# A change to a kernel

A Trainium2 kernel in raw Bass. Each change is traced through the code before it is run; then its result is given, and at the end why.

## The inputs

From the reference program:

~~~python
D_MODEL = 1024
BATCH = 1
SEQ = 512
DEPTH = 2
A_HEADS = 4
A_DK = 64
A_DV = 64
B_HEADS = 8
B_GROUPS = 2
B_HPG = B_HEADS // B_GROUPS
B_DH = 64
C_HEADS = 4
C_DH = 64
MIX_WIDTH = A_HEADS * A_DV + B_HEADS * B_DH + C_HEADS * C_DH
D_FF = 4 * D_MODEL
ROPE_THETA = 500000.0
ROT_DIM = B_DH // 4
EPS = 1e-6
NEG_BIG = -1e30
POS_BIG = 1e30
TINY = 1e-30
HGRN_CHUNK = 64
CMP_BLOCK = 32
CMP_STRIDE = 16
CMP_HIDDEN = 128
SEL_BLOCK = 64
SEL_TOPK = 16
WINDOW = 512
NSA_QBLOCK = 64
FOX_QBLOCK = 128
IN_SPLIT = (
    A_HEADS * A_DK, A_HEADS * A_DK, A_HEADS * A_DV, A_HEADS * A_DV,
    B_HEADS * B_DH,
    B_GROUPS * B_DH, B_GROUPS * B_DH,
    B_GROUPS * B_DH, B_GROUPS * B_DH,
    B_GROUPS * B_DH, B_GROUPS * B_DH,
    3 * B_HEADS,
    C_HEADS * C_DH, C_HEADS * C_DH, C_HEADS * C_DH, C_HEADS,
)
IN_WIDTH = sum(IN_SPLIT)
GRID_W = 64
Q_BLOCK = 128
A_HEAD_DIM = 64
A_ROT = A_HEAD_DIM // 4
A_Q = A_HEADS * 2 * A_HEAD_DIM
A_K = A_HEADS * 2 * A_HEAD_DIM
B_NOPE = 64
def setup_inputs(seed=0):
    out = dict(first_inputs(seed))
    for name, value in second_inputs(seed + 1).items():
        if name != "x":
            out[name + "_2"] = value
    return out
def setup_inputs(seed=0):
    import zlib
    import numpy as np
    out = dict(_drawn_inputs(seed))
    spreads = {}
    factors = {'hgrn_lb_logits': 2.873,
     'hgrn_onorm_g': 4.092,
     'nsa_qn_g': 8.0,
     'nsa_kn_g': 8.0,
     'nsa_cmp_pos': 5.445,
     'fox_qn_g': 5.579,
     'fox_kn_g': 6.067,
     'fox_fb': 27.41,
     'even_lam_q1_2': 7.242,
     'even_lam_k1_2': 8.0,
     'even_lam_q2_2': 8.0,
     'even_lam_k2_2': 6.391,
     'even_subln_g_2': 33.202,
     'even_q_norm_g_2': 8.0,
     'even_w_uq_2': 2.927,
     'even_kv_norm_g_2': 8.0,
     'odd_rel_bias_2': 43.86,
     'b_router_group_2': 6.918,
     'b_router_expert_2': 20.98}
    for name, (base, spread) in spreads.items():
        noise = np.random.default_rng([zlib.crc32(name.encode()), seed]).standard_normal(out[name].shape)
        drawn = base * np.exp(spread * noise) if base else spread * noise
        out[name] = jnp.asarray(drawn.astype(out[name].dtype))
    for name, factor in factors.items():
        out[name] = (out[name] * factor).astype(out[name].dtype)
    return out
~~~

## The kernel

This version passes the check below. Parts that the changes do not touch are left out, as marked.

~~~python
import math
from contextlib import ExitStack
import concourse.bass as bass
from concourse import mybir
F32 = mybir.dt.float32
U32 = mybir.dt.uint32
ALU = mybir.AluOpType
ACT = mybir.ActivationFunctionType
AX = mybir.AxisListType
ADD, SUB, MUL, MAX, MIN = ALU.add, ALU.subtract, ALU.mult, ALU.max, ALU.min
NEG = -1e30
TINY = 1e-30
S, D = 512, 1024
CAP = 128
NBLK = (S - CAP + 127) // 128
ROWS = CAP + 128 * NBLK
NE = 32
BIG = 1 << 20
OFF = {}
_o = 0
for _n, _w in (("ident", 128), ("mask", 512), ("utri", 128), ("ustr", 128), ("ones", 128), ("hm", 1024),
               ("rope", 64), ("ropec", 16), ("cmadd", 128), ("cmmul", 128), ("tokid", 8)):
    OFF[_n] = (_o, _w)
    _o += _w
NCONST = _o
def constants():
    import numpy as np
    c = np.zeros((128, NCONST), np.float32)
    def at(name):
        o, w = OFF[name]
        return c[:, o:o + w]
    p = np.arange(128)
    at("ident")[:] = np.eye(128)
    at("mask")[:] = np.where(np.arange(512)[None, :] - 384 <= p[:, None], 0.0, NEG)
    at("utri")[:] = (p[:, None] <= p[None, :])
    at("ustr")[:] = (p[:, None] < p[None, :])
    at("ones")[:] = 1.0
    hm = at("hm").reshape(128, 8, 128)
    hm[:, 0] = np.eye(128)
    for i in range(7):
        L = 1 << i
        s, t = p[:, None], p[None, :]
        hm[:, 1 + i] = (s // (2 * L) == t // (2 * L)) & (s // L % 2 == 0) & (t // L % 2 == 1)
    c[:, OFF["hm"][0]:OFF["hm"][0] + 1024] = hm.reshape(128, 1024)
    inv = np.float32(500000.0) ** (-np.arange(0, 16, 2, dtype=np.float32) / np.float32(16))
    ang = np.arange(S, dtype=np.float32)[:, None] * inv[None, :].astype(np.float32)
    r = np.stack([np.cos(ang), np.sin(ang)], 1).reshape(4, 128, 16).transpose(1, 0, 2)
# ... lines 48 to 61 left out
    return {"c_main": c, "c_rope2": np.ascontiguousarray(r2.reshape(128, 128).astype(np.float32)),
            "c_eio": np.tile(np.arange(32, dtype=np.float32)[None, :], (128, 1)),
            "c_big": np.full((ROWS, NE), BIG, np.uint32)}
class Sem:
    def __init__(self, handle):
        self.h, self.n = handle, 0
    def add(self, k):
        self.n += k
        return (self, self.n)
class Queue:
    def __init__(self, prog, name, chained):
        self.prog, self.name, self.chained = prog, name, chained
        self.sem = prog.sem("q_" + name)
        self.eng = {"pe": prog.nc.tensor, "dve": prog.nc.vector, "act": prog.nc.scalar,
                    "pool": prog.nc.gpsimd, "sp": prog.nc.sync}[name]
        self.seen = {}
    def wait(self, *deps):
        for sem, value in flat(deps):
            if self.seen.get(sem, 0) < value:
                self.seen[sem] = value
                self.eng.wait_ge(sem.h, value)
    def __call__(self, fn, *deps, chain=None):
        chain = self.chained if chain is None else chain
        self.wait(deps, self.last() if chain else ())
        tok = self.sem.add(1)
        fn(self.eng).then_inc(self.sem.h, 1)
        return tok
    def last(self):
        return (self.sem, self.sem.n)
    def dma(self, sem, fn, *deps):
        self.wait(deps)
        tok = sem.add(16)
        fn(self.eng).then_inc(sem.h, 16)
        return tok
def flat(x):
    if isinstance(x, tuple) and len(x) == 2 and isinstance(x[0], Sem):
        if x[1] > 0:
            yield x
        return
    for y in x:
        if y is not None:
            yield from flat(y)
class Ring:
    def __init__(self, bufs, free=()):
        self.bufs = bufs
        self.free = [free for _ in bufs]
        self.held = [False] * len(bufs)
        self.at = 0
    def take(self):
        for _ in self.bufs:
            i = self.at
            self.at = (self.at + 1) % len(self.bufs)
            if not self.held[i]:
                self.held[i] = True
                return i, self.bufs[i], self.free[i]
        raise RuntimeError("all held")
    def give(self, i, *toks):
        self.held[i] = False
        self.free[i] = toks
def run_lagged(units):
    live = []
    units = iter(units)
    more = True
    while more or live:
        if more:
            try:
                live.append(next(units))
            except StopIteration:
                more = False
        nxt = []
        for g in live:
            try:
                next(g)
                nxt.append(g)
            except StopIteration:
                pass
        live = nxt
class Program:
    def __init__(self, nc, ctx, A, out):
        self.nc, self.ctx, self.A, self.out = nc, ctx, A, out
        self.nsem = 0
        self.T = Queue(self, "pe", False)
        self.V = Queue(self, "dve", True)
        self.C = Queue(self, "act", True)
        self.G = Queue(self, "pool", True)
        self.Y = Queue(self, "sp", False)
        self.total = 52900
        self.mem = ctx.enter_context(nc.sbuf_tensor("mem", [128, self.total], F32))
        self.memu = ctx.enter_context(nc.sbuf_tensor("memu", [128, 160], U32))
        self.banks = Ring([ctx.enter_context(nc.psum_tensor(f"ps{i}", [128, 512], F32)) for i in range(8)])
        self.top = 0
    def sem(self, name):
        self.nsem += 1
        return Sem(self.ctx.enter_context(self.nc.semaphore(f"{name}_{self.nsem}")))
    def m(self, off, n, parts=128, p0=0):
        assert off + n <= self.total, (off, n)
        return self.mem[p0:p0 + parts, off:off + n]
    def alloc(self, n):
        o = self.top
        self.top += n
        assert self.top <= self.total, self.top
        return o
    def now(self):
        return (self.T.last(), self.V.last(), self.C.last(), self.G.last())
    def mm(self, out, pairs, *deps, start=True, stop=True, skip=False):
        def fn(e):
            n = len(pairs)
            for i, (a, b) in enumerate(pairs):
                r = e.matmul(out, a, b, start=(start and i == 0), stop=(stop and i == n - 1),
                             skip_group_check=skip)
            return r
        return self.T(fn, *deps)
    def tr(self, items, *deps):
        ident = self.ident
        def fn(e):
            for o, i in items:
                k = i.shape[0]
                r = e.transpose(o, i, ident[0:k, 0:k])
            return r
        return self.T(fn, *deps)
    def tt(self, out, a, b, op, *deps, q=None, **kw):
        return (q or self.V)(lambda e: e.tensor_tensor(out, a, b, op), *deps, **kw)
    def ts(self, out, a, s1, s2, op0, op1=None, *deps, q=None, **kw):
        if op1 is None:
            return (q or self.V)(lambda e: e.tensor_scalar(out, a, s1, None, op0), *deps, **kw)
        return (q or self.V)(lambda e: e.tensor_scalar(out, a, s1, s2, op0, op1), *deps, **kw)
    def stt(self, out, a, s, b, op0, op1, *deps, **kw):
        return self.V(lambda e: e.scalar_tensor_tensor(out, a, s, b, op0, op1), *deps, **kw)
    def act(self, out, a, f, *deps, chain=None, **kw):
        return self.C(lambda e: e.activation(out, a, f, **kw), *deps, chain=chain)
    def red(self, out, a, op, *deps, negate=False):
        return self.V(lambda e: e.tensor_reduce(out, a, AX.X, op, negate=negate), *deps)
    def rec(self, out, a, *deps):
        return self.V(lambda e: e.reciprocal(out, a), *deps)
    def rsqrt(self, x, scale, eps, *deps):
        a = self.ts(x, x, scale, eps, MUL, ADD, *deps)
        a = self.act(x, x, ACT.Sqrt, a)
        return self.rec(x, x, a)
    def copy(self, out, a, *deps, **kw):
        return self.V(lambda e: e.tensor_copy(out, a), *deps, **kw)
    def load(self, pairs, *deps, q=None, name="ld"):
        q = q or self.Y
        s = self.sem(name)
        for o, i in pairs:
            tok = q.dma(s, (lambda o, i: lambda e: e.dma_start(o, i))(o, i), *deps)
        return tok
    def wstart(self, chunks, slots):
        self.chunks, self.wnext, self.wuse = chunks, 0, 0
        self.wsem = {}
        self.wready = {}
        for s in slots:
            self.wissue(s, ())
    def wissue(self, slot, deps):
        if self.wnext >= len(self.chunks):
            return
        i = self.wnext
        self.wnext += 1
        if slot not in self.wsem:
            self.wsem[slot] = self.sem("w")
        for fn in self.chunks[i](self.m(slot, 4096)):
            tok = self.Y.dma(self.wsem[slot], fn, *deps)
        self.wready[i] = (slot, tok)
    def wtake(self):
        slot, tok = self.wready[self.wuse]
        self.wuse += 1
        return slot, self.m(slot, 4096), tok
    def wgive(self, slot, *deps, keep=True):
        if keep:
            self.wissue(slot, deps)
def dram_chunk(src, k, cols, parts=128):
    c0, n = cols
    def make(buf):
        dst = buf[0:parts, 0:k * n].rearrange("p (k n) -> p k n", k=k)
        s = src[:, c0:c0 + n].rearrange("(k p) n -> p k n", p=parts)
        return [lambda e: e.dma_start(dst, s)]
    return make
def bc(ap, axis, n):
    a = ap.unsqueeze(axis)
    sh = list(a.shape)
    sh[axis] = n
    return a.broadcast_to(sh)
def weight_chunks(A):
# ... lines 244 to 249 left out
        for which in range(2):
# ... lines 251 to 259 left out
    for c in range(0, 1952, 512):
        out.append(dram_chunk(w, 8, (c, min(512, 1952 - c))))
    def mla(buf):
        a = buf[:, 0:1536].rearrange("p (k n) -> p k n", k=2)
        return [lambda e: e.dma_start(a, A["even_w_uq_2"][0].rearrange("(k p) n -> p k n", p=128)),
                lambda e: e.dma_start(buf[:, 1536:2560], A["even_w_ukv_2"][0])]
    out.append(mla)
    for n in range(2):
# ... lines 268 to 275 left out
def moe(A, out, l):
    for e in range(NE):
        out.append(dram_chunk(A["w_gate_2"][l, e], 8, (0, 512)))
        out.append(dram_chunk(A["w_up_2"][l, e], 8, (0, 512)))
        out.append(dram_chunk(A["w_down_2"][l, e], 4, (0, 1024)))
def build(nc, A, out):
    ctx = ExitStack()
    with ctx:
        P = Program(nc, ctx, A, out)
        setup(P)
        for l in range(2):
            first_layer(P, l)
        for l in range(2):
            second_layer(P, l)
        finish(P)
def setup(P):
    A = P.A
    P.X = P.m(P.alloc(4096), 4096).rearrange("p (t n) -> p t n", t=4)
    P.HTo = P.alloc(4096)
    P.HT = P.m(P.HTo, 4096).rearrange("p (k n) -> p k n", k=8)
    P.slots = [P.alloc(4096) for _ in range(4)]
    co = P.alloc(NCONST)
    def const(name):
        o, w = OFF[name]
        return P.m(co + o, w)
    P.ident = const("ident")
    P.cmask, P.utri, P.ustr, P.ones = const("mask"), const("utri"), const("ustr"), const("ones")
    P.hm = const("hm").rearrange("p (l n) -> p l n", l=8)
    P.rope = const("rope").rearrange("p (t n) -> p t n", t=4)
    P.ropec = const("ropec")
    P.cmadd = const("cmadd").rearrange("p (t n) -> p t n", t=4)
    P.cmmul = const("cmmul").rearrange("p (t n) -> p t n", t=4)
    P.tokid = const("tokid")
    sm = P.alloc(1120)
    P.g = []
    n = 0
    def take(w):
        nonlocal n
        n += w
        return P.m(sm + n - w, w)
    pairs = [(P.m(co, NCONST), A["c_main"])]
    P.lg = take(4).rearrange("p (j l) -> p j l", j=2)
# ... lines 318 to 329 left out
    P.small = take(160)
    P.lbw = take(24)
    P.eps = take(4)
    assert n <= 1120
    xs = P.sem("x")
    for t in range(4):
        P.xload = P.Y.dma(xs, (lambda t: lambda e: e.dma_start(P.X[:, t, :], A["x"][0, 128 * t:128 * t + 128, :]))(t))
    P.cload = P.load(pairs)
    P.wstart(weight_chunks(A), P.slots)
    P.V(lambda e: e.memset(P.eps[:, 0:1], 0.0))
    P.L0 = P.top
    P.jA = P.m(P.L0, 0 + 512)
    P.V.wait(P.cload, P.xload)
    P.C.wait(P.cload, P.xload, P.V.last())
    P.T.wait(P.cload, P.xload)
    P.G.wait(P.cload, P.xload)
    w = P.lbw[:, 0:4].rearrange("p (j l) -> p j l", j=2)
    mx = P.lbw[:, 4:6]
    P.red(mx, P.lg, MAX)
    t = P.tt(w, P.lg, bc(mx, 2, 2), SUB)
    t = P.act(w, w, ACT.Exp, t)
    P.red(mx, w, ADD, t)
    P.rec(mx, mx)
    P.tt(w, w, bc(mx, 2, 2), MUL)
    P.lb = P.lbw[:, 8:12].rearrange("p (l j) -> p l j", l=2)
# ... lines 355 to 357 left out
    P.olb = P.lbw[:, 12:16].rearrange("p (l j) -> p l j", l=2)
    P.ts(P.olb, P.lb, -1.0, 1.0, MUL, ADD)
def transpose_x(P, scratch, norm=None, deps=()):
    done = []
    ring = Ring([P.m(scratch + 1024 * i, 1024) for i in range(2)], deps)
    for t in range(4):
        if norm is not None:
# ... lines 365 to 368 left out
            src = xn
            rd = P.act(xn, P.X[:, t, :], ACT.Copy, r, scale=ss)
        else:
            src, rd = P.X[:, t, :], P.V.last()
        for half in range(2):
            b, bank, bf = P.banks.take()
            v = bank[:, :].rearrange("p (k n) -> p k n", k=4)
            tk = P.tr([(v[:, k, :], src[:, 128 * (4 * half + k):128 * (4 * half + k) + 128]) for k in range(4)],
                      rd, bf)
            dst = P.HT[:, 4 * half:4 * half + 4, 128 * t:128 * t + 128]
            if norm is not None:
                e = P.tt(dst, v, bc(norm[:, 4 * half:4 * half + 4], 2, 128), MUL, tk, deps)
# ... lines 381 to 386 left out
    return done
def proj_tok(P, LT, lready, k, n, evac, wap, wtok, slot, keep=True, M=4):
    for t in range(M):
        b, bank, bf = P.banks.take()
        o = bank[:, 0:n]
        tk = P.mm(o, [(LT[:, kk, 128 * t:128 * t + 128], wap[:, kk, 0:n]) for kk in range(k)],
                  wtok, bf, lready)
        e = evac(t, o, tk)
        P.banks.give(b, e)
    if slot is not None:
        P.wgive(slot, tk, keep=keep)
    return tk
class Evac:
    def __init__(self, P):
        self.P, self.n = P, 0
    def __call__(self, out, a, *deps):
        self.n += 1
        if self.n % 2:
            return self.P.act(out, a, ACT.Copy, *deps, chain=False)
        return self.P.copy(out, a, *deps, chain=False)
def head_norm(P, x, n, d, gain, scratch, *deps):
    sq = scratch[:, 0:n * d].rearrange("p (n d) -> p n d", n=n)
    ss = P.small[:, 16:16 + n]
    P.tt(sq, x, x, MUL, *deps)
    P.red(ss, sq, ADD)
    P.rsqrt(ss, 1.0 / d, 1e-6)
    np_ = x.shape[0]
    P.tt(x, x, bc(ss, 2, d)[0:np_], MUL)
    return P.tt(x, x, bc(gain, 1, n)[0:np_], MUL)
def rope(P, x, n, half, cs, scratch, *deps):
    p = x.shape[0]
    a = scratch[0:p, 0:n * half].rearrange("p (n d) -> p n d", n=n)
# ... lines 419 to 428 left out
class Rings:
    def __init__(self, P, o, deps):
        def ring(n):
            nonlocal o
            r = Ring([P.m(o + 512 * i, 512) for i in range(n)], deps)
            o += 512 * n
            return r
        self.S, self.E, self.T, self.M = ring(3), ring(4), ring(3), ring(2)
        self.sc = 0
    SIZE = 12 * 512
def softmax_rows(P, R, qk, nk, mask, sums, negm, ready):
    b, bank, bf = P.banks.take()
# ... lines 441 to 455 left out
def turn_and_apply(P, R, ev, ei, eb, x, nk, vf, out, odeps, start, dv):
    n = nk // 128
    b, bank, bf = P.banks.take()
    tk = P.tr([(bank[:, 128 * i:128 * i + 128], eb[:, 128 * i:128 * i + 128]) for i in range(n)], x, bf)
    R.E.give(ei, tk)
    ti, tb, tf = R.T.take()
    c = ev(tb[:, 0:nk], bank[:, 0:nk], tk, tf)
    P.banks.give(b, c)
    yield None
    tk = P.mm(out, [(tb[:, 128 * i:128 * i + 128], vf(i)) for i in range(n)], c, odeps, start=start, skip=True)
    R.T.give(ti, tk)
    yield tk
def first_layer(P, l):
    A, g = P.A, P.g[l]
# ... lines 470 to 472 left out
    PJ = P.m(PJo, 4 * 2588).rearrange("p (t n) -> p t n", t=4)
    MIXo = PJo + 4 * 2588
    MIX = P.m(MIXo, 4096).rearrange("p (t n) -> p t n", t=4)
    W = MIXo + 4096
# ... lines 477 to 481 left out
    slot, buf, wt = P.wtake()
# ... lines 483 to 485 left out
        b, bank, bf = P.banks.take()
# ... lines 487 to 506 left out
        slot, buf, wt = P.wtake()
        w = buf[:, 0:8 * n].rearrange("p (k n) -> p k n", k=8)
        def evac(t, o, tk, c0=c0, n=n):
            r = ev(PJ[:, t, c0:c0 + n], o, tk, ph)
            pjt.append(r)
            return r
# ... lines 513 to 521 left out
    AT = P.m(base, 16384).rearrange("p (k n) -> p k n", k=32)
# ... lines 523 to 525 left out
        slot, buf, wt = P.wtake()
# ... lines 527 to 537 left out
    for n in range(2):
        acc = [P.banks.take() for _ in range(4)]
        for kq in range(4):
# ... lines 541 to 548 left out
            P.wgive(slot, tk)
def mix_out(P, MIX, evac, keep=True):
    ph = P.now()
    done = []
    for t in range(4):
        for half in range(2):
# ... lines 555 to 566 left out
        slot, buf, wt = P.wtake()
        w = buf.rearrange("p (k n) -> p k n", k=8)
        proj_tok(P, P.HT, done, 8, 512, lambda t, o, tk: evac(t, n, o, tk), w, wt, slot, keep=keep)
def hgrn(P, l, PJ, MIX, hg, pjt, W):
# ... lines 571 to 578 left out
    AR = Ring([P.m(scratch_o + 512 * i, 512) for i in range(3)], P.now())
    used = ()
    def pv(h, items, c, last):
        b, bank, bf = acc[h // 2]
        def fn(e):
            for i, (a, s, t) in enumerate(items):
                o = bank[:, (h % 2) * 256 + 64 * t:(h % 2) * 256 + 64 * t + 64]
                r = e.matmul(o, a, PJ[:, s, 64 * h:64 * h + 64], start=(first[h // 2] and i == 0),
                             stop=(last and i == len(items) - 1), skip_group_check=True)
            return r
        st = first[h // 2]
        def fn2(e, st=st):
            for i, (a, s, t) in enumerate(items):
                o = bank[:, (h % 2) * 256 + 64 * t:(h % 2) * 256 + 64 * t + 64]
                r = e.matmul(o, a, PJ[:, s, 64 * h:64 * h + 64], start=(st and i == 0), stop=True,
                             skip_group_check=True)
            return r
# ... lines 596 to 600 left out
        b, bank, bf = P.banks.take()
        ai, ab, af = AR.take()
        if lev < 8:
            def fn(e):
                for t in range(4):
                    s = slice(128 * t, 128 * t + 128)
                    r = e.matmul(bank[:, s], k[rows, j, s], q[rows, j, s], start=True, stop=True)
                return r
# ... lines 609 to 614 left out
            def fn(e):
                for i, (s, t) in enumerate(((0, 1), (2, 3))):
                    r = e.matmul(bank[:, 128 * i:128 * i + 128], k[rows, j, 128 * s:128 * s + 128],
                                 q[rows, j, 128 * t:128 * t + 128], start=True, stop=True)
                return r
# ... lines 620 to 624 left out
            def fn(e):
                for s in range(2):
                    r = e.matmul(bank[:, 256 * s:256 * s + 256], k[rows, j, 128 * s:128 * s + 128],
                                 q[rows, j, 256:512], start=True, stop=True)
                return r
# ... lines 630 to 638 left out
    def all_units():
# ... lines 640 to 642 left out
        for lev in range(1, 10):
            L = 1 << (lev - 1)
# ... lines 645 to 658 left out
    O = P.m(W, 1024)
# ... lines 660 to 665 left out
    G = P.m(W + 2048, 1024).rearrange("p (t n) -> p t n", t=4)
# ... lines 667 to 673 left out
def nsa(P, l, PJ, MIX, W):
# ... lines 675 to 677 left out
    R = Rings(P, W, ph)
    o = W + Rings.SIZE
    QT = P.m(o, 2048).rearrange("p (i n) -> p i n", i=4)
    KT = P.m(o + 2048, 1024).rearrange("p (i n) -> p i n", i=2)
    TG = P.m(o + 3072, 1024, parts=64).rearrange("p (g n) -> p g n", g=2)
# ... lines 683 to 692 left out
        b, bank, bf = P.banks.take()
# ... lines 694 to 720 left out
    KC = P.m(H0 + 512, 32)
    VB = [P.m(H0 + 544 + 256 * i, 256) for i in range(2)]
# ... lines 723 to 725 left out
    for which in range(2):
        pl = P.load([(pr, P.A["nsa_cmp_pos"][l, which])], P.now())
        b, bank, bf = P.banks.take()
# ... lines 729 to 737 left out
        slot, buf, wt = P.wtake()
        w1 = buf[0:64, :].rearrange("p (l n) -> p l n", l=32)
        b, bank, bf = P.banks.take()
# ... lines 741 to 759 left out
            def fn(e, bank=bank):
                for gg in range(2):
                    r = e.matmul(bank[0:31, 64 * gg:64 * gg + 64], hv[:, gg, 0:31], w2[:, 0, :], start=True, stop=True)
                return r
# ... lines 764 to 783 left out
            def fn(e, bank=bank):
                for gg in range(2):
                    r = e.matmul(bank[:, 64 * gg:64 * gg + 64], hr[:, gg].rearrange("p i n -> p (i n)"), w2[:, 1, :],
                                 start=True, stop=True)
                return r
# ... lines 789 to 795 left out
    SUM = P.m(H0 + 1600, 192)
    TMP = P.m(H0 + 1792, 512)
    def units():
        for t in range(4):
            st = {}
            yield cmp_unit(t, st)
            for kind in range(2):
                yield from (att(t, kind, i, st) for i in range(8))
            yield fin(t, st)
# ... lines 805 to 813 left out
            def fn(e):
                for h in range(4):
                    rows = slice(64 * gg, 64 * gg + 64)
                    r = e.matmul(v[:, h, 0:31], QT[rows, h, 128 * t:128 * t + 128], KC[rows, 0:31],
                                 start=True, stop=True)
                return r
# ... lines 820 to 831 left out
        b, bank, bf = P.banks.take()
# ... lines 833 to 838 left out
        b, bank, bf = P.banks.take()
        def fn(e):
            for gg in range(2):
                r = e.matmul(bank[:, 256 * gg:256 * gg + 256], tb[:, 128 * gg:128 * gg + 128], VB[gg],
                             start=True, stop=True)
            return r
# ... lines 845 to 882 left out
def fox(P, l, PJ, MIX, W):
# ... lines 884 to 886 left out
    R = Rings(P, W, ph)
    o = W + Rings.SIZE
    QT = P.m(o, 1024).rearrange("p (i n) -> p i n", i=2)
    KT = P.m(o + 1024, 1024).rearrange("p (i n) -> p i n", i=2)
    NC = P.m(P.HTo, 2048).rearrange("p (h n) -> p h n", h=4)
# ... lines 892 to 896 left out
        b, bank, bf = P.banks.take()
# ... lines 898 to 915 left out
    b, bank, bf = P.banks.take()
    cq = P.m(H0 + 32, 16)
    def fn(e):
        for t in range(4):
            for j in range(t + 1):
                r = e.matmul(bank[:, 4 * t:4 * t + 4], P.utri if j == t else P.ones, lv[:, j, :],
                             start=(j == 0), stop=(j == t))
        return r
# ... lines 924 to 929 left out
        b, bank, bf = P.banks.take()
        def fn(e, bank=bank):
            for t in range(4):
                for j in range(t + 1):
                    r = e.matmul(bank[:, 128 * t:128 * t + 128], lb[:, 128 * j:128 * j + 128],
                                 P.utri if j == t else P.ones, start=(j == 0), stop=(j == t))
            return r
# ... lines 937 to 940 left out
    SUM = P.m(H0 + 576, 64)
    def units():
        for t in range(4):
            st = {}
            for h in range(4):
                yield att(t, h, st)
            yield fin(t, st)
# ... lines 948 to 967 left out
    def fin(t, st):
        yield
        yield
        yield
        r = SUM[:, 4 * (t % 2):4 * (t % 2) + 4]
        P.rec(r, r, st["tk"], P.C.last())
        ob = st["o"]
        e = P.tt(MIX[:, t, 768:1024].rearrange("p (h d) -> p h d", h=4),
                 ob[1][:, 0:256].rearrange("p (h d) -> p h d", h=4), bc(r, 2, 64), MUL)
        P.banks.give(ob[0], e)
    run_lagged(units())
def layer_norm(P, t, gb, bb, deps, junk):
    x = P.X[:, t, :]
    s = P.small[:, 40 + 4 * t:44 + 4 * t]
    P.red(s[:, 0:1], x, ADD, deps)
    r = P.ts(s[:, 0:1], s[:, 0:1], -1.0 / D, None, MUL)
    a = P.act(x, x, ACT.Identity, r, bias=s[:, 0:1])
    a = P.act(junk, x, ACT.Square, accum_out=s[:, 1:2])
    P.rsqrt(s[:, 1:2], 1.0 / D, 1e-5, a)
    P.ts(x, x, s[:, 1:2], None, MUL)
    P.tt(x, x, gb, MUL)
    return P.tt(x, x, bb, ADD)
def ln_all(P, l, names, o):
    ph = P.now()
    gb, bb = P.m(o, 1024), P.m(o + 1024, 1024)
    junk = P.m(o + 2048, 1024)
    ld = P.load([(gb, P.A[names[0]][l].partition_broadcast(128)), (bb, P.A[names[1]][l].partition_broadcast(128))], ph)
    for t in range(4):
        layer_norm(P, t, gb, bb, (ld, ph), junk)
def second_layer(P, l):
# ... lines 998 to 1001 left out
    if l == 0:
        MIX = even_mixer(P)
    else:
        MIX = odd_mixer(P)
# ... lines 1006 to 1009 left out
def even_mixer(P):
    A = P.A
# ... lines 1012 to 1015 left out
    QKV = P.m(o, 6144).rearrange("p (t n) -> p t n", t=4)
    LC = P.m(o + 6144, 1664).rearrange("p (t n) -> p t n", t=4)
    MIX = P.m(o + 7808, 4096).rearrange("p (t n) -> p t n", t=4)
    ro = o + 11904
    R = Rings(P, ro, ph)
    w0 = ro + Rings.SIZE
    for c in range(4):
        slot, buf, wt = P.wtake()
# ... lines 1024 to 1028 left out
    QT = P.m(w0, 2048).rearrange("p (i n) -> p i n", i=4)
    KT = P.m(w0 + 2048, 2048).rearrange("p (i n) -> p i n", i=4)
    HB = P.HTo
# ... lines 1032 to 1055 left out
        for q, dst, scale in ((0, QT, 0.125), (1, KT, 1.0)):
# ... lines 1057 to 1063 left out
    SUM = P.m(HB + 1416, 64)
    obs = {}
    def units():
        for t in range(4):
            for h in range(4):
                yield att(t, h)
            yield fin(t)
# ... lines 1071 to 1092 left out
    def fin(t):
        yield
        yield
        yield
        ob = obs[t]
        dst = MIX[:, t, 0:512]
        e = P.copy(dst, ob[1][:, :], ob[3], ph)
        P.banks.give(ob[0], e)
        head_norm(P, dst.rearrange("p (h d) -> p h d", h=4), 4, 128, sg, sc)
    run_lagged(units())
    ph = P.now()
    slot, buf, wt = P.wtake()
    wuq = buf[:, 0:1536].rearrange("p (k n) -> p k n", k=2)
    wukv = buf[:, 1536:2560]
    UQ = P.m(o, 3072).rearrange("p (t n) -> p t n", t=4)
    QT2o = o + 3072
    QT2 = P.m(QT2o, 2048, parts=96).rearrange("p (i n) -> p i n", i=4)
    UKV = P.m(w0, 4096).rearrange("p (t n) -> p t n", t=4)
    KT2 = P.m(P.HTo + 2048, 2048, parts=96).rearrange("p (i n) -> p i n", i=4)
    kf = P.m(o + 5120, 384)
    for t in range(4):
# ... lines 1114 to 1116 left out
        b, bank, bf = P.banks.take()
        tk = P.tr([(bank[:, 128 * i:128 * i + 128], LC[:, t, 128 * i:128 * i + 128]) for i in range(3)], r, bf)
        LT = P.m(ro, 384)
# ... lines 1120 to 1132 left out
    scale = (96.0) ** -0.5
    for hg in range(2):
        R = Rings(P, ro, P.now())
        for t in range(4):
            ph = P.now()
            kv = kf.rearrange("p (h d) -> p h d", h=4)
            uk = UKV[:, t, 512 * hg:512 * hg + 512].rearrange("p (h d) -> p h d", h=4)
            P.copy(kv[:, :, 0:64], uk[:, :, 0:64], ph)
            r = P.copy(kv[:, :, 64:96], bc(LC[:, t, 384:416], 1, 4))
            for q in range(2):
                b, bank, bf = P.banks.take()
# ... lines 1144 to 1146 left out
                e = P.act((QT2, KT2)[q][:, :, 128 * t:128 * t + 128],
                          bank[0:96, :].rearrange("p (i n) -> p i n", i=4), ACT.Copy, tk, ph,
                          scale=(scale, 1.0)[q])
                P.banks.give(b, e)
        ready = P.now()
        ob2 = {}
        def att2(t, i):
# ... lines 1154 to 1166 left out
        def fin2(t):
            yield
            yield
            yield
            ob = ob2[t]
            r = SUM[:, 4 * (t % 2):4 * (t % 2) + 4]
            P.rec(r, r, ob[3], P.C.last())
            c0 = 512 + 256 * hg
            e = P.tt(MIX[:, t, c0:c0 + 256].rearrange("p (h d) -> p h d", h=4),
                     ob[1][:, 0:256].rearrange("p (h d) -> p h d", h=4), bc(r, 2, 64), MUL)
            P.banks.give(ob[0], e)
        def units2():
            for t in range(4):
                for i in range(4):
                    yield att2(t, i)
                yield fin2(t)
        run_lagged(units2())
    return MIX
def odd_mixer(P):
    A = P.A
    ev = Evac(P)
    o = P.L0
    ph = P.now()
    hd = transpose_x(P, 0, None, ph)
    QKV = P.m(o, 12288).rearrange("p (t n) -> p t n", t=4)
    ro = o + 12288
    R = Rings(P, ro, ph)
    w0 = ro + Rings.SIZE
    TB = Ring([P.m(w0 + 896 * i, 896) for i in range(2)], ph)
    QK = Ring([P.m(P.HTo + 1024 * i, 1024) for i in range(3)])
    SUM = P.m(P.HTo + 3072, 128)
    for c in range(6):
        slot, buf, wt = P.wtake()
        w = buf.rearrange("p (k n) -> p k n", k=8)
        proj_tok(P, P.HT, hd, 8, 512, lambda t, ps, tk: ev(QKV[:, t, 512 * c:512 * c + 512], ps, tk, ph), w, wt, slot)
    ready = P.now()
    rel = A["rel"]
    rsem = [P.sem("rel") for _ in range(2)]
    qkt, tbt = {}, {}
    def load_bias(h):
        i, tb, f = TB.take()
        P.Y.dma(rsem[i], lambda e: e.dma_start(tb[0:64, :], rel[h, :, 1:15, :].rearrange("c j n -> c (j n)")), f, ready)
        tk = P.Y.dma(rsem[i], lambda e: e.dma_start(tb[64:128, :], rel[h, :, 0:14, :].rearrange("c j n -> c (j n)")), f)
        tbt[h] = (i, tb, tk)
    def prep(hp):
        qi, qb, qf = QK.take()
        toks = []
        for q in range(2):
            b, bank, bf = P.banks.take()
            tk = P.tr([(bank[:, 128 * t:128 * t + 128],
                        QKV[:, t, 1024 * q + 128 * hp:1024 * q + 128 * hp + 128]) for t in range(4)], ready, bf)
            e = P.act(qb[:, 512 * q:512 * q + 512], bank[:, :], ACT.Copy, tk, qf, scale=(0.125, 1.0)[q], chain=False)
            P.banks.give(b, e)
            toks.append(e)
        qkt[hp] = (qi, qb, toks)
        yield
    load_bias(0)
    def units():
        yield prep(0)
        for hp in range(8):
            if hp < 7:
                yield prep(hp + 1)
            for hh in range(2):
                if 2 * hp + hh + 1 < 16:
                    load_bias(2 * hp + hh + 1)
                st = {}
                for t in range(4):
                    yield att(hp, hh, t, st)
                yield fin(hp, hh, st)
# ... lines 1236 to 1257 left out
    def fin(hp, hh, st):
        h = 2 * hp + hh
        yield
        yield
        yield
        r = SUM[:, 4 * (h % 2):4 * (h % 2) + 4]
        P.rec(r, r, st["tk"], P.C.last())
        ob = st["o"]
        e = P.tt(QKV[:, :, 64 * h:64 * h + 64], ob[1][:, 0:256].rearrange("p (t d) -> p t d", t=4),
                 bc(r, 2, 64), MUL)
        P.banks.give(ob[0], e)
    run_lagged(units())
    return QKV
def experts(P, l):
    A = P.A
    o = P.L0
    ph = P.now()
    hd = transpose_x(P, 0, None, ph)
    xs = P.sem("xd")
    for t in range(4):
        xd = P.Y.dma(xs, (lambda t: lambda e: e.dma_start(P.xd[128 * t:128 * t + 128, :], P.X[:, t, :]))(t), ph)
    ini = P.load([(P.tab[l][:, :], A["c_big"])])
    wr = P.m(o, 288).rearrange("p (k n) -> p k n", k=8)
    rb = P.m(o + 288, 36)
# ... lines 1282 to 1287 left out
    b, bank, bf = P.banks.take()
    def fn(e):
        for t in range(4):
            for k in range(8):
                r = e.matmul(bank[:, 36 * t:36 * t + 36], P.HT[:, k, 128 * t:128 * t + 128], wr[:, k, :],
                             start=(k == 0), stop=(k == 7))
        return r
# ... lines 1295 to 1306 left out
    sc1 = P.m(o + 940, 8)
    i8 = P.memu[:, 128:136]
    P.V(lambda e: e.memset(gp, -3e38), hd)
    for t in range(4):
        P.copy(gp[:, 0:4], lg[:, t, 0:4])
        P.V(lambda e: e.max(m8, gp))
        P.V(lambda e: e.max_index(i8, m8, gp))
        P.copy(idf, i8)
        P.ts(goh, ei[:, 0:4], idf[:, 0:1], None, ALU.is_equal)
        nm = P.ts(sc1[:, 0:1], m8[:, 0:1], -1.0, None, MUL)
        x = P.act(ex[:, 0:4], lg[:, t, 0:4], ACT.Exp, nm, bias=sc1[:, 0:1], accum_out=sc1[:, 1:2])
        mv = ml[:, 0:32].rearrange("p (g n) -> p g n", g=4)
        P.tt(mv, lg[:, t, 4:36].rearrange("p (g n) -> p g n", g=4), bc(goh, 2, 8), MUL)
# ... lines 1320 to 1322 left out
        P.V(lambda e: e.max_index(i8, m8, ml[:, 0:32]))
        P.copy(idf, i8)
        for k in range(2):
            P.ts(oh[:, k, t, :], ei, idf[:, k:k + 1], None, ALU.is_equal)
        y = P.tt(sc1[:, 2:3], m8[:, 1:2], m8[:, 0:1], SUB)
        y = P.act(sc1[:, 3:4], sc1[:, 2:3], ACT.Exp, y)
        P.ts(sc1[:, 4:5], sc1[:, 3:4], 1.0, None, ADD, None, y, x)
        P.tt(sc1[:, 4:5], sc1[:, 4:5], sc1[:, 1:2], MUL)
        P.rec(gt[:, t, 0:1], sc1[:, 4:5])
        P.tt(gt[:, t, 1:2], gt[:, t, 0:1], sc1[:, 3:4], MUL)
    ohs = P.m(o + 1000, 128).rearrange("p (t n) -> p t n", t=4)
    r = P.tt(ohs, oh[:, 0], oh[:, 1], ADD)
    b, bank, bf = P.banks.take()
    def fn(e):
        for t in range(4):
            for j in range(t + 1):
                r = e.matmul(bank[:, 32 * t:32 * t + 32], P.ustr if j == t else P.ones, ohs[:, j, :],
                             start=(j == 0), stop=(j == t))
        for j in range(4):
            r = e.matmul(bank[:, 128:160], P.ones, ohs[:, j, :], start=(j == 0), stop=(j == 3))
        return r
    tk = P.T(fn, r, bf)
    rk = P.m(o + 1130, 160)
    e = P.copy(rk, bank[:, 0:160], tk)
    P.banks.give(b, e)
    P.ts(rk[:, 0:128], rk[:, 0:128], 32.0, None, MUL)
    P.tt(rk[:, 0:128].rearrange("p (t n) -> p t n", t=4), rk[:, 0:128].rearrange("p (t n) -> p t n", t=4),
         bc(ei, 1, 4), ADD)
    du = P.memu[:, 136:144]
    tu = P.memu[:, 144:152]
    for k in range(2):
        P.tt(oh[:, k], oh[:, k], rk[:, 0:128].rearrange("p (t n) -> p t n", t=4), MUL)
        P.red(idf.rearrange("p (t k) -> p t k", t=4)[:, :, k], oh[:, k], ADD)
    P.copy(tu, P.tokid)
    d = P.copy(du, idf)
    cnt = P.memu[0:1, 152:153]
    mc = P.m(o + 1290, 1)
    P.red(mc, rk[:, 128:160], MAX)
    P.cnt_ready = P.copy(P.memu[:, 152:153], mc)
    ss = P.sem("scat")
    for t in range(4):
        for k in range(2):
            i = 2 * t + k
            sct = P.G.dma(ss, (lambda i: lambda e: e.indirect_dma_start(
                P.tab[l].rearrange("r (e u) -> (r e) u", u=1), bass.IndirectOffsetOnAxis(du[:, i:i + 1], 0),
                tu[:, i:i + 1], None))(i), d, ini)
    IDX = P.memu[:, 0:64].rearrange("p (a e) -> p a e", a=2)
    il = P.load([(IDX[0:CAP, 0, :], P.tab[l][0:CAP, :])], sct, P.now())
    hx = P.V(lambda e: e.tensor_single_scalar(IDX[0:CAP, 1, :], IDX[0:CAP, 0, :], 1, ALU.logical_shift_right), il)
    o1 = o + 1300
    XG = Ring([P.m(o1 + 1024 * i, 1024) for i in range(2)])
    XT = Ring([P.m(o1 + 2048 + 8 * CAP * i, 8 * CAP) for i in range(2)])
    HD = Ring([P.m(o1 + 4096 + 512 * i, 512) for i in range(2)])
    SG = Ring([P.m(o1 + 5120 + 512 * i, 512) for i in range(2)])
    YY = Ring([P.m(o1 + 6144 + 1024 * i, 1024) for i in range(2)])
    xtra = []
    e0 = o1 + 8192
    while e0 + 4096 <= P.total:
        xtra.append(e0)
        P.wissue(e0, (ph,))
        e0 += 4096
    gsem = [P.sem("gx") for _ in range(2)]
    ysem = [P.sem("ys") for _ in range(2)]
    z = [P.V((lambda b_: lambda e: e.memset(b_, 0.0))(b_), ph) for b_ in XG.bufs]
    ev = Evac(P)
    gath = {}
    ytok = []
    def gather(e_):
        gi, gb, gf = XG.take()
        tk = P.G.dma(gsem[gi], lambda e: e.indirect_dma_start(
            gb[0:CAP, :], None, P.xd[:, :], bass.IndirectOffsetOnAxis(IDX[0:CAP, 1, e_:e_ + 1], 0),
            bounds_check=S - 1, oob_is_err=False), gf, hx, xd, z)
        gath[e_] = (gi, gb, tk)
    def turn(e_):
        gi, gb, gtk = gath[e_]
        xi, xb, xf = XT.take()
        xv = xb.rearrange("p (k n) -> p k n", k=8)
        cs = []
        for half in range(2):
            b, bank, bf = P.banks.take()
            v = bank[:, 0:4 * CAP].rearrange("p (k n) -> p k n", k=4)
            tk = P.tr([(v[:, k, :], gb[0:CAP, 128 * (4 * half + k):128 * (4 * half + k) + 128]) for k in range(4)],
                      gtk, bf)
            c = ev(xv[:, 4 * half:4 * half + 4, :], v, tk, xf)
            P.banks.give(b, c)
            cs.append(c)
        XG.give(gi, tk)
        return xi, xv, cs
    gather(0)
    gather(1)
    nxt = turn(0)
    ngive = P.wnext + 0
    def up(e_, cur):
        xi, xv, cs = cur
        outs = []
        for _ in range(2):
            slot, buf, wt = P.wtake()
            w = buf.rearrange("p (k n) -> p k n", k=8)
            b, bank, bf = P.banks.take()
            def fn(e, bank=bank, w=w):
                for c in range(4):
                    for k in range(8):
                        r = e.matmul(bank[:, CAP * c:CAP * c + CAP], w[:, k, 128 * c:128 * c + 128], xv[:, k, :],
                                     start=(k == 0), stop=(k == 7))
                return r
# ... lines 1428 to 1431 left out
        (b0, g_, t0), (b1, u_, t1) = outs
        si, sb, sf = SG.take()
        n = 4 * CAP
        x = P.act(sb[:, 0:n], g_[:, 0:n], ACT.Exp, t0, sf, scale=-1.0, chain=False)
        P.ts(sb[:, 0:n], sb[:, 0:n], 1.0, None, ADD, None, x)
        P.rec(sb[:, 0:n], sb[:, 0:n])
        x = P.tt(sb[:, 0:n], sb[:, 0:n], g_[:, 0:n], MUL)
        P.banks.give(b0, x)
        hi, hb, hf = HD.take()
        x = P.tt(hb[:, 0:n], sb[:, 0:n], u_[:, 0:n], MUL, t1, hf)
        P.banks.give(b1, x)
        SG.give(si, x)
        return hi, hb, x
    def down(e_, hi, hb, x):
        slot, buf, wt = P.wtake()
        w = buf.rearrange("p (k n) -> p k n", k=4)
        yi, yb, yf = YY.take()
        es = []
        for n in range(2):
            b, bank, bf = P.banks.take()
            tk = P.mm(bank[0:CAP, :], [(hb[:, CAP * k:CAP * k + CAP], w[:, k, 512 * n:512 * n + 512]) for k in range(4)],
                      wt, bf, x)
            c = ev(yb[0:CAP, 512 * n:512 * n + 512], bank[0:CAP, :], tk, yf)
            P.banks.give(b, c)
            es.append(c)
        give(slot, tk)
        HD.give(hi, tk)
        y = P.G.dma(ysem[yi], lambda e: e.indirect_dma_start(
            P.yd[:, :], bass.IndirectOffsetOnAxis(IDX[0:CAP, 0, e_:e_ + 1], 0), yb[0:CAP, :], None,
            bounds_check=2 * S - 1, oob_is_err=False), es)
        YY.give(yi, y)
        ytok.append(y)
    def give(slot, tk):
        P.wgive(slot, tk, keep=slot not in xtra or P.wnext < P.wuse_end)
    P.wuse_end = P.wuse + 3 * NE
    for e_ in range(NE):
        cur = nxt
        hdn = up(e_, cur)
        if e_ + 1 < NE:
            nxt = turn(e_ + 1)
        if e_ + 2 < NE:
            gather(e_ + 2)
        down(e_, *hdn)
    P.extra_done = ytok[-2:]
    overflow(P, l)
    ph = P.now()
    YB = P.m(o, 8192).rearrange("p (t k n) -> p t k n", t=4, k=2)
    P.idle_extra = None
    yl = P.load([(YB[:, t], P.yd[256 * t:256 * t + 256, :].rearrange("(p k) n -> p k n", k=2)) for t in range(4)],
                ytok, ph)
    alpha = 4 ** 0.25
    for t in range(4):
        x = P.X[:, t, :]
        P.ts(x, x, alpha, None, MUL, None, yl, ph)
        for k in range(2):
            P.stt(x, YB[:, t, k, :], gt[:, t, k:k + 1], x, MUL, ADD)
def overflow(P, l):
    pass
def finish(P):
    s = P.sem("out")
    ph = P.now()
    for t in range(4):
        tk = P.Y.dma(s, (lambda t: lambda e: e.dma_start(P.out[0, 128 * t:128 * t + 128, :], P.X[:, t, :]))(t), ph)
    P.Y.wait(tk)
_INS = ['x', 'norm1_g', 'w_in', 'hgrn_lb_logits', 'hgrn_onorm_g', 'nsa_qn_g', 'nsa_kn_g', 'nsa_cmp_pos', 'nsa_cmp_w1',
        'nsa_cmp_w2', 'fox_qn_g', 'fox_kn_g', 'fox_fb', 'w_o', 'norm2_g', 'w_up', 'w_down', 'even_w_in_2',
        'even_lam_q1_2', 'even_lam_k1_2', 'even_lam_q2_2', 'even_lam_k2_2', 'even_subln_g_2', 'even_q_norm_g_2',
        'even_w_uq_2', 'even_kv_norm_g_2', 'even_w_ukv_2', 'even_w_o_2', 'odd_w_qkv_2',
        'odd_w_o_2', 'ln1_g_2', 'ln1_b_2', 'ln2_g_2', 'ln2_b_2', 'w_router_group_2', 'b_router_group_2',
        'w_router_expert_2', 'b_router_expert_2', 'w_gate_2', 'w_up_2', 'w_down_2']
def kernel(**inputs):
    import numpy as np
    import concourse.bacc as bacc
    from concourse.bass_utils import run_bass_kernel_spmd
    nc = bacc.Bacc("TRN2", target_bir_lowering=False, num_devices=1)
    data = {n: np.ascontiguousarray(inputs[n]) for n in _INS}
    data.update(constants())
    for n in ("norm1_g", "norm2_g"):
        data[n] = np.ascontiguousarray(data[n].reshape(2, 8, 128).transpose(0, 2, 1))
    data["hgrn_lb_logits"] = np.ascontiguousarray(data["hgrn_lb_logits"].reshape(2, 2, 128).transpose(2, 1, 0).reshape(128, 4))
    rb = np.asarray(inputs["odd_rel_bias_2"])[0]
    rel = np.full((16, 64, 15, 64), NEG, np.float32)
    for c in range(64):
        c0 = min(max(c - 8, 0), 48)
        rel[:, c, :, c0:c0 + 16] = rb[:, :, c0 - c + 15:c0 - c + 31]
    data["rel"] = rel
    arrays, A = {}, {}
    for n, a in data.items():
        arrays[f"in_{n}"] = a
        A[n] = nc.dram_tensor(f"in_{n}", a.shape, mybir.dt.from_np(a.dtype), kind="ExternalInput").ap()
    out = nc.dram_tensor("out_0", (1, S, D), F32, kind="ExternalOutput").ap()
    scr = {"xd": nc.dram_tensor("xd", (S, D), F32, kind="Internal").ap(),
           "yd": nc.dram_tensor("yd", (2 * S, D), F32, kind="Internal").ap(),
           "tab": [nc.dram_tensor(f"tab{i}", (ROWS, NE), U32, kind="Internal").ap() for i in range(2)]}
    Program.xd, Program.yd, Program.tab = scr["xd"], scr["yd"], scr["tab"]
    build(nc, A, out)
    r = run_bass_kernel_spmd(nc, [arrays], core_ids=[0])
    return r.results[0]["out_0"]
~~~

## The check

Each version is built for the chip and then run in the instruction-level simulator with its race detector on. The run must end, and the outputs must be finite and agree with the reference within bounds. A version can fail by a data race, a semaphore race, a deadlock, NaN or inf, wrong values, a read of memory that it has not written, or a refusal by the build. The simulator fills memory that was never written with NaN and refuses most reads of bytes that still belong to an earlier tile.

## Change 1, to the kernel above

~~~diff
--- before.py
+++ after.py
@@ -11,7 +11,7 @@
 NEG = -1e30
 TINY = 1e-30
 S, D = 512, 1024
-CAP = 128
+CAP = 64
 NBLK = (S - CAP + 127) // 128
 ROWS = CAP + 128 * NBLK
 NE = 32
@@ -149,6 +149,8 @@
         self.mem = ctx.enter_context(nc.sbuf_tensor("mem", [128, self.total], F32))
         self.memu = ctx.enter_context(nc.sbuf_tensor("memu", [128, 160], U32))
         self.banks = Ring([ctx.enter_context(nc.psum_tensor(f"ps{i}", [128, 512], F32)) for i in range(8)])
+        self.osem = {n: ctx.enter_context(nc.semaphore("over_" + n)) for n in
+                     ("idx", "w", "row", "gath", "turn", "xt", "up", "sig", "v", "down", "y", "out")}
         self.top = 0
     def sem(self, name):
         self.nsem += 1
@@ -1358,6 +1360,7 @@
     cnt = P.memu[0:1, 152:153]
     mc = P.m(o + 1290, 1)
     P.red(mc, rk[:, 128:160], MAX)
+    P.copy(P.memu[:, 64:96], rk[:, 128:160])
     P.cnt_ready = P.copy(P.memu[:, 152:153], mc)
     ss = P.sem("scat")
     for t in range(4):
@@ -1473,7 +1476,9 @@
             gather(e_ + 2)
         down(e_, *hdn)
     P.extra_done = ytok[-2:]
-    overflow(P, l)
+    for q in (P.T, P.V, P.C, P.G, P.Y):
+        q.wait(P.now(), ytok[-2:])
+    overflow(P, l, IDX, xtra, XG.bufs[0], P.m(o1 + 2048, 1024), HD.bufs[0], SG.bufs[0], YY.bufs[0])
     ph = P.now()
     YB = P.m(o, 8192).rearrange("p (t k n) -> p t k n", t=4, k=2)
     P.idle_extra = None
@@ -1485,8 +1490,90 @@
         P.ts(x, x, alpha, None, MUL, None, yl, ph)
         for k in range(2):
             P.stt(x, YB[:, t, k, :], gt[:, t, k:k + 1], x, MUL, ADD)
-def overflow(P, l):
-    pass
+def overflow(P, l, IDX, xtra, XGb, XTb, HDb, SGb, YYb):
+    nc, A = P.nc, P.A
+    nc.all_engine_barrier()
+    for q in (P.T, P.V, P.C, P.G, P.Y):
+        q.wait(P.cnt_ready)
+    nc.all_engine_barrier()
+    most = nc.values_load(P.memu[0:1, 152:153], min_val=0, max_val=512)
+    with nc.If(most > CAP):
+        with nc.Fori(0, NE) as e_:
+            have = nc.values_load(P.memu[0:1, 64:64 + NE][:, bass.ds(e_, 1)], min_val=0, max_val=512)
+            with nc.If(have > CAP):
+                with nc.Fori(0, NBLK) as r_:
+                    with nc.If(have > r_ * 128 + CAP):
+                        overflow_block(P, l, e_, r_, xtra, XGb, XTb, HDb, SGb, YYb)
+def overflow_block(P, l, e_, r_, slots, XGb, XTb, HDb, SGb, YYb):
+    nc, A = P.nc, P.A
+    T, V, C, G, Y = nc.tensor, nc.vector, nc.scalar, nc.gpsimd, nc.sync
+    s = P.osem
+    wg, wu, wd = (P.m(x, 4096) for x in slots[0:3])
+    oi, ox = P.memu[:, 153:154], P.memu[:, 154:155]
+    nc.all_engine_barrier()
+    Y.dma_start(oi, P.tab[l][bass.ds(r_ * 128 + CAP, 128), bass.ds(e_, 1)],
+                allow_slow_non_contiguous=True).then_inc(s["idx"], 16)
+    for buf, name, k in ((wg, "w_gate_2", 8), (wu, "w_up_2", 8), (wd, "w_down_2", 4)):
+        Y.dma_start(buf.rearrange("p (k n) -> p k n", k=k),
+                    A[name][l][bass.ds(e_, 1)].rearrange("o (k p) n -> p (o k) n", p=128)).then_inc(s["w"], 16)
+    V.wait_ge(s["idx"], 16)
+    V.tensor_single_scalar(ox, oi, 1, ALU.logical_shift_right).then_inc(s["row"], 1)
+    V.memset(XGb, 0.0).then_inc(s["row"], 1)
+    G.wait_ge(s["row"], 2)
+    G.indirect_dma_start(XGb, None, P.xd[:, :], bass.IndirectOffsetOnAxis(ox, 0),
+                         bounds_check=S - 1, oob_is_err=False).then_inc(s["gath"], 16)
+    T.wait_ge(s["gath"], 16)
+    T.wait_ge(s["w"], 48)
+    xv = XTb.rearrange("p (k n) -> p k n", k=8)
+    bk = [b for b in P.banks.bufs[0:6]]
+    for half in range(2):
+        for k in range(4):
+            t = T.transpose(bk[half][:, 128 * k:128 * k + 128],
+                            XGb[:, 128 * (4 * half + k):128 * (4 * half + k) + 128], P.ident)
+        t.then_inc(s["turn"], 1)
+    for half in range(2):
+        V.wait_ge(s["turn"], half + 1)
+        V.tensor_copy(xv[:, 4 * half:4 * half + 4, :],
+                      bk[half][:, :].rearrange("p (k n) -> p k n", k=4)).then_inc(s["xt"], 1)
+    T.wait_ge(s["xt"], 2)
+    for buf, bank in ((wg, bk[2]), (wu, bk[3])):
+        w = buf.rearrange("p (k n) -> p k n", k=8)
+        for c in range(4):
+            for k in range(8):
+                t = T.matmul(bank[:, 128 * c:128 * c + 128], w[:, k, 128 * c:128 * c + 128], xv[:, k, :],
+                             start=(k == 0), stop=(k == 7))
+        t.then_inc(s["up"], 1)
+    C.wait_ge(s["up"], 1)
+    C.activation(SGb, bk[2][:, :], ACT.Exp, scale=-1.0).then_inc(s["sig"], 1)
+    V.wait_ge(s["sig"], 1)
+    V.tensor_scalar(SGb, SGb, 1.0, None, ADD).then_inc(s["v"], 1)
+    V.wait_ge(s["v"], 1)
+    V.reciprocal(SGb, SGb).then_inc(s["v"], 1)
+    V.wait_ge(s["v"], 2)
+    V.tensor_tensor(SGb, SGb, bk[2][:, :], MUL).then_inc(s["v"], 1)
+    V.wait_ge(s["v"], 3)
+    V.wait_ge(s["up"], 2)
+    V.tensor_tensor(HDb, SGb, bk[3][:, :], MUL).then_inc(s["v"], 1)
+    T.wait_ge(s["v"], 4)
+    w = wd.rearrange("p (k n) -> p k n", k=4)
+    for n in range(2):
+        for k in range(4):
+            t = T.matmul(bk[4 + n][:, :], HDb[:, 128 * k:128 * k + 128], w[:, k, 512 * n:512 * n + 512],
+                         start=(k == 0), stop=(k == 3))
+        t.then_inc(s["down"], 1)
+    for n in range(2):
+        V.wait_ge(s["down"], n + 1)
+        V.tensor_copy(YYb[:, 512 * n:512 * n + 512], bk[4 + n][:, :]).then_inc(s["y"], 1)
+    G.wait_ge(s["y"], 2)
+    G.indirect_dma_start(P.yd[:, :], bass.IndirectOffsetOnAxis(oi, 0), YYb, None,
+                         bounds_check=2 * S - 1, oob_is_err=False).then_inc(s["out"], 16)
+    G.wait_ge(s["out"], 16)
+    nc.all_engine_barrier()
+    ids = sorted(h.num for h in s.values())
+    assert ids == list(range(ids[0], ids[0] + len(ids)))
+    G.dma_reset(range(ids[0], ids[0] + len(ids)))
+    G.sem_clear(range(ids[0], ids[0] + len(ids)))
+    nc.all_engine_barrier()
 def finish(P):
     s = P.sem("out")
     ph = P.now()
~~~

### Trace

1. Hunks in order.
 - `CAP = 64`: table rows, the IDX load, XG rows, XT size, bank widths, HD/SG widths.
 - `osem`: twelve semaphores.
 - `P.copy(P.memu[:, 64:96], rk[:, 128:160])`: per-expert counts.
 - Five queue waits before `overflow`, and new arguments to it.
 - `overflow`: two barriers, `values_load`, If/Fori nests.
 - `overflow_block`: three weight slots, memu columns 153 and 154, XG, XT, HD, SG, YY, banks 0 to 5, `tab`, `xd`, `yd`, then a reset and clear.

2. Table shape. NBLK = (512-64+127)//128 = 4 and ROWS = 64+512 = 576. Block 0 reads rows 64..191, block 1 rows 192..319, block 3 rows 448..575: all inside. The largest rank is 511, since a token picks two different experts and gives one expert at most one entry. `c_big` is built from the same ROWS, so unused entries hold BIG.

3. Main path with 64 rows. Each transpose takes `gb[0:64, ...]` with `ident[0:64, 0:64]` and writes [128, 64]; four fill columns 0..255 of a bank. `xv` is [128, 8, 64], 512 words. In `up`, c = 0 fills columns 0..63 and c = 3 fills 192..255. Each c finishes all eight k before the next start flag, so clearing has_written bits costs no open group (the Trainium skill, PSUM page: the clear touches bits, not data). `down` uses `hb[:, 64k:64k+64]` against `bank[0:64, :]`. SG and HD use n = 256 of 512. This path is consistent.

4. Do the buffers handed over have the block's widths? With o = L0 = 4096+4096+16384+2392+1120 = 28088, o1 = 29388. XT has two buffers of 512 words from o1+2048, and the block takes 1024 from there: exactly both, ending at o1+3072, below HD at o1+4096. `XG.bufs[0]` is 1024 wide, HD and SG are 512, YY is 1024. All carry 128 partitions.

5. Are there three spare slots, and are they idle? e0 = 37580, 41676, 45772 are accepted (the last ends at 49868); the next would end at 53964 > 52900. So `slots[0:3]` is exactly the list. In `give`, an xtra slot is reissued only while `P.wnext < P.wuse_end`, so every chunk put in one belongs to this layer's 96 and was consumed before the loop ended. Prefetches for the next layer sit only in the four regular slots, which the block does not touch.

6. memu columns. IDX holds 0..63, counts 64..95, i8 128..135, du 136..143, tu 144..151, maximum 152, oi 153, ox 154; the tensor has 160. Both count copies are on V, which is chained, and `cnt_ready` is the later one. An fp32 count up to 512 converts exactly, and `ones` puts it in partition 0 as well.

7. Entry ordering. `q.wait(P.now(), ytok[-2:])` makes all five queues wait for T, V, C and the last scatter on each ysem. `flat` walks the list properly, as it is not a tuple headed by a Sem. Gathers were waited on by T's transposes. The later `q.wait(P.cnt_ready)` adds nothing because `seen` is already higher; the wait exists unconditionally. Does code in the If corrupt `seen`? The block uses raw engines and `osem` only, so the bookkeeping holds on a skipped branch too.

8. Block, first stage. `idx` reaches 16 from one DMA. `w` reaches 48 only when all three complete; the DMA page of the Trainium skill warns against intermediate values under a shared semaphore, but T waits for the full sum. V computes ox, then memsets XGb; `row` = 2 needs both. G gathers after 2, so the zero fill cannot land over gathered rows. T waits `gath` 16 and `w` 48. BIG>>1 exceeds 511 and is skipped, leaving zeros.

9. PSUM stages. T writes bank 0, turn = 1, then bank 1, turn = 2; V reads bank 0 at turn 1 while T may write bank 1. These are different banks. T waits xt = 2, writes bank 2 (up = 1) and bank 3 (up = 2). C reads bank 2 at up 1; V touches SGb and bank 2 only after sig 1. V reads bank 3 after up 2. Banks 4 and 5 follow with down 1 and 2. No bank is met by two engines at once.

10. Same-engine reads. The Vector page warns that DRAIN does not make read-after-write safe. Add gives v = 1, reciprocal waits 1 and gives 2, the multiply waits 2 and gives 3, the HDb product waits 3 and gives 4; T waits 4. The YY copies give y = 1, 2 and G waits 2. oi reaches G through idx, V and row.

11. Operands. Weights: `[ds(e_,1)]` gives [1,1024,512] for gate and up, rearranged to [128,8,512]; down gives [128,4,1024]. Both fill 4096 words. Down uses HDb [128,128] slices with 512 columns, one bank. G touches only SBUF and DRAM. oi is [128,1] against a [128,1] table slice; Y itself waited for `sct` before the IDX load, so the table is written.

12. Second trip: can a wait be met by old values? G waits `out` 16, the last link of a chain covering Y's DMAs, T, C (through sig) and V. Then a barrier, reset and clear of the asserted contiguous ids, and another barrier. Every osem wait precedes the first barrier; every new increment follows the second. The queues' own semaphores and in-flight prefetch semaphores are outside the range. The twelve are allocated in a row; the total semaphore count has left-out contributors and cannot be formed.

13. Control flow agreement. Barriers stand inside Ifs, so all engines must branch alike. Each compares a value loaded from the same unchanged memu cell. Fori counts 0..31 and 0..3; a count of 150 passes r = 0 (64), fails r = 1 (192), and covers ranks 64..149.

14. After the block. YB spans o..o+8192 and overlaps XG, XT, HD, SG and YY. Its loads come from Y after the closing barrier, or, when skipped, behind the entry waits. Every `yd` row is written by the main path or a block.

15. One residue: a count load on G at layer 0 against V's rewrite of columns 64..95 and 152 at layer 1. The entry barriers of layer 1 come after that rewrite. Any overflow block orders the maximum's load, but loads of `have` for later experts have no printed barrier behind them. Whether If/Fori close with a join, or G signals in a left-out line, is not shown; the distance is a whole mixer. No certain fault follows.

16. Weighing: nothing printed fails on every schedule. The riskiest new access is the repeated use of `osem` across trips, closed by `G.wait_ge(s["out"], 16)` and the barriers around `sem_clear`. The forecast is a pass, with the register-load residue as the main doubt.

Verdict before the run: it passes the check (chance of passing: 77 in 100).

### Result

The version failed with a data race.

~~~text
RaceCondition: Single-core race (core 0)
WRITE(memu) without proper synchronization with prior op READ(memu) which is Pool_sequencer instruction #455, but this WRITE is only synchronized with Pool_sequencer instructions through #431.
Prior Instruction I-16592 :  PL TensorLoad out=[R[Pool_tmp_load_memu_16585]] in=[dt.uint32@memu_set:R[Pool_tmp_16590][[160, 1], [1, 1]], dt.uint32@memu_set:R[Pool_tpb_base_hi][[160, 1], [1, 1]]] 
Current Instruction I-19431 : DVE TensorCopy wait:S[q_dve_2]>=2350 out=[dt.uint32@memu_set+64:[[160, 128], [1, 32]]] in=[dt.float32@mem_set+29346:[[52900, 128], [1, 32]]]  update:S[q_dve_2]++1
~~~

## Trying a fix

Step 15 of the trace found this fault: Pool load I-16592 (#455) matches its later `have` reads, DVE copy I-19431 is layer 1's rewrite of `memu` columns 64 to 95, and its ordering reaches only #431. An unconditional barrier ending `overflow` covers every engine's `have` and `most` loads.

~~~diff
--- before.py
+++ after.py
@@ -1505,4 +1505,5 @@
                     with nc.If(have > r_ * 128 + CAP):
                         overflow_block(P, l, e_, r_, xtra, XGb, XTb, HDb, SGb, YYb)
+    nc.all_engine_barrier()
 def overflow_block(P, l, e_, r_, slots, XGb, XTb, HDb, SGb, YYb):
     nc, A = P.nc, P.A
~~~

The barrier stands outside every If and Fori, so all five engines meet it on each path, after their last register loads and before any layer 1 write of columns 64 to 95 or 152. It takes no space and no entry of `osem`. The remaining risk is a fault that only layer 1 shows, such as the second use of the twelve semaphores or a wrong value in the overflow blocks. A pass is likely. Chance of passing: 86 in 100.

The patched version passed the check.

The pass bears out the pairing and the barrier as its cure; on a chip the patched version was not run. The barrier joins all five engines where only the register loads and Vector's later write need order, and it stands also in layer 1, which has no later rewrite. A barrier just before `P.copy(P.memu[:, 64:96], rk[:, 128:160])` is another place, untested.

## Why change 1 failed

The rule that decides is the detector's: a write needs an order after every earlier read of the same bytes by another engine. Before the change nothing printed loaded a register from `memu`, so no such read existed to outlive its layer.

The Trainium skill's overview calls unsynchronized access to the same memory a real hazard. A late Pool could read layer 1's count and branch apart from the others, but it would have to lag by a mixer.

The trace in hindsight. Step 15 found the very pair, "a count load on G at layer 0 against V's rewrite of columns 64..95", and noted that the loads of `have` have "no printed barrier behind them". It then discounted this with "the distance is a whole mixer" and concluded "No certain fault follows". Distance in the program is not an order, and the detector asks for a chain of waits.

The printed code offered none. `values_load` increments no queue semaphore, so the `P.now()` taken after `overflow` names no Pool increment that follows Pool's load. Layer 1's entry barriers follow the rewrite, and its copy carries no dependency argument.

Step 6 asked only who writes columns 64..95 within one layer, not who still reads them from the layer before. Step 13 relied on an "unchanged memu cell" without closing its lifetime. Step 16 then called the repeated use of `osem` the riskiest new access, although the barriers around its clear close it, and forecast a pass with the open register load as the main doubt. The patched version keeps that use of `osem` unchanged and passes.

To carry over. When engines load loop or branch values from a buffer that a later layer rewrites, look for a wait or barrier after the last load and before the rewrite; a queue semaphore's count reached before the loads provides none, however far apart the two stand.
